# A change to a kernel

A Trainium2 kernel in Tile for eight cores. Each change is traced through the code before it is run; then its result is given, and at the end why.

## The inputs

From the reference program:

~~~python
D_MODEL = 1024
BATCH = 1
SEQ = 512
DEPTH = 2
N_META = 16
CHUNK = 64
PAD = CHUNK - N_META
N_MIXERS = 2
RMS_EPS = 1e-6
RET_HEADS = 4
RET_DK = 256
RET_DV = 512
RET_QK = RET_HEADS * RET_DK
RET_V = RET_HEADS * RET_DV
RET_IN = 2 * RET_QK + 2 * RET_V
ROPE_BASE = 10000.0
DN_HEADS = 8
DN_DK = 128
DN_DV = 256
DN_QK = DN_HEADS * DN_DK
DN_V = DN_HEADS * DN_DV
DN_CONV_CH = 2 * DN_QK + DN_V
DN_IN = DN_CONV_CH + DN_V + 2 * DN_HEADS
CONV_K = 4
FFN_HIDDEN = ((8 * D_MODEL + 3 * 256 - 1) // (3 * 256)) * 256
N_RET_LAYERS = (DEPTH + 1) // 2
N_DN_LAYERS = DEPTH // 2
kernel_name = "hybrid_retention_gated_deltanet_meta"
_drawn_inputs = setup_float32
def setup_float32(seed: int = 0) -> dict:
    key = jax.random.key(0)
    ks = jax.random.split(key, 20)
    f32 = jnp.float32
    nrm = lambda k, shape, fan_in: jax.random.normal(k, shape, f32) * (fan_in ** -0.5)
    gain = lambda k, shape: 1.0 + 0.02 * jax.random.normal(k, shape, f32)
    dt = jnp.exp(jax.random.uniform(ks[9], (N_DN_LAYERS, DN_HEADS), f32)
                 * (math.log(0.1) - math.log(0.001)) + math.log(0.001))
    return {
        "x": jax.random.normal(ks[0], (BATCH, SEQ, D_MODEL), f32),
        "meta_tokens": jax.random.normal(ks[1], (N_META, D_MODEL), f32),
        "mix_norm_w": gain(ks[2], (DEPTH, D_MODEL)),
        "ffn_norm_w": gain(ks[3], (DEPTH, D_MODEL)),
        "ret_w_in": nrm(ks[4], (N_RET_LAYERS, D_MODEL, RET_IN), D_MODEL),
        "ret_gn_w": gain(ks[5], (N_RET_LAYERS, RET_DV)),
        "ret_w_out": nrm(ks[6], (N_RET_LAYERS, RET_V, D_MODEL), RET_V),
        "dn_w_in": nrm(ks[7], (N_DN_LAYERS, D_MODEL, DN_IN), D_MODEL),
        "dn_conv_w": nrm(ks[8], (N_DN_LAYERS, CONV_K, DN_CONV_CH), CONV_K),
        "dn_a_log": jnp.log(jax.random.uniform(ks[10], (N_DN_LAYERS, DN_HEADS), f32, 1.0, 16.0)),
        "dn_dt_bias": dt + jnp.log(-jnp.expm1(-dt)),
        "dn_norm_w": gain(ks[11], (N_DN_LAYERS, DN_DV)),
        "dn_w_out": nrm(ks[12], (N_DN_LAYERS, DN_V, D_MODEL), DN_V),
        "ffn_w_gate": nrm(ks[13], (DEPTH, D_MODEL, FFN_HIDDEN), D_MODEL),
        "ffn_w_up": nrm(ks[14], (DEPTH, D_MODEL, FFN_HIDDEN), D_MODEL),
        "ffn_w_down": nrm(ks[15], (DEPTH, FFN_HIDDEN, D_MODEL), FFN_HIDDEN),
        "final_norm_w": gain(ks[16], (D_MODEL,)),
    }
def setup_float32(seed=0):
    import zlib
    import numpy as np
    out = dict(_drawn_inputs(seed))
    spreads = {}
    factors = {'ffn_norm_w': 3.005, 'ret_gn_w': 3.975, 'dn_norm_w': 6.46, 'final_norm_w': 2.86}
    for name, (base, spread) in spreads.items():
        noise = np.random.default_rng([zlib.crc32(name.encode()), seed]).standard_normal(out[name].shape)
        drawn = base * np.exp(spread * noise) if base else spread * noise
        out[name] = __import__('jax').numpy.asarray(drawn.astype(out[name].dtype))
    for name, factor in factors.items():
        out[name] = (out[name] * factor).astype(out[name].dtype)
    return out
def setup_inputs():
    return {k: jnp.asarray(v).astype(jnp.bfloat16) for k, v in setup_float32(0).items()}
~~~

## The kernel

This version passes the check below. Parts that the changes do not touch are left out, as marked.

~~~python
import ml_dtypes
import numpy as np
import concourse.bass as bass
import concourse.tile as tile
from concourse import mybir
F32 = mybir.dt.float32
BF16 = mybir.dt.bfloat16
F16 = mybir.dt.float16
ALU = mybir.AluOpType
ACT = mybir.ActivationFunctionType
AX = mybir.AxisListType
P = 128
D = 1024
NTOK = 528
C = 88
G = 3
T = 2 * C
NCH = 6
EPS = 1e-6
GROUPS = [list(range(8))]
ORDER = "0424343441431304042001303030123010112110310132301322011201222132002012333100201200011222313331312122222000103131202102012010200031211101012301102333201202310201220102102120012010120312023310210021201120121212120120242021120010021211321112002222211100041202212012022401"
def input_shard_spec():
    w8 = ("core_a", "core_b", "hbm")
    return {
        "ret_w_out": (None, None, w8),
        "dn_w_out": (None, None, w8),
        "ffn_w_gate": (None, None, w8),
        "ffn_w_up": (None, None, w8),
        "ffn_w_down": (None, None, w8),
        "ffn_norm_w": (None, w8),
        "final_norm_w": (w8,),
        "dn_a_log": (None, w8),
        "dn_dt_bias": (None, w8),
    }
def _tables():
# ... lines 36 to 63 left out
def kernel(tc, ins, outs):
# ... lines 65 to 75 left out
    with ExitStack() as es:
        E = mybir.EngineType
        es.enter_context(tc.manual_schedule(engines={E.PE, E.DVE, E.Activation, E.Pool}))
        _Build(tc, ins, outs, consts, es).run()
class _Clock:
    LAT = 180.0
    def __init__(self):
        self.free = {"PE": 0.0, "DVE": 0.0, "ACT": 0.0, "POOL": 0.0, "DMA": 0.0}
        self.wrote = {}
        self.last = 0.0
    @staticmethod
    def key(ap):
        return ap.tensor.name
    def send(self, src, dst, nbytes):
        go = max(self.free["POOL"], self.wrote[src][1] + self.LAT) + 50
        self.free["POOL"] = go
        self.free["DMA"] = max(self.free["DMA"], go + 370) + (nbytes * 2.85 if nbytes > 64 else 16)
        arrived = self.free["DMA"] + 350
        self.wrote[dst] = ("DMA", arrived)
        return arrived
    def load(self, after, dst, ns):
        pass
    def store(self, src, ns):
        pass
    def op(self, eng, cost, reads, writes):
        t = self.free[eng]
        for k in reads:
            e, w = self.wrote.get(k, (eng, 0.0))
            t = max(t, w if e == eng else w + self.LAT)
        end = t + cost
        self.free[eng] = end
        for k in writes:
            self.wrote[k] = (eng, end)
        self.last = max(self.last, end)
        return end
def _free(ap):
    n = 1
    for d in ap.shape[1:]:
        n *= d
    return n
class _Engine:
    def __init__(self, clk, name, eng):
        self._clk, self._name, self._eng = clk, name, eng
    def __getattr__(self, op):
        fn = getattr(self._eng, op)
        clk, name = self._clk, self._name
        def call(*args, **kw):
            aps = [a for a in list(args) + list(kw.values()) if hasattr(a, "tensor")]
            out = kw.get("out", args[0] if args else None)
            reads = [clk.key(a) for a in aps if a is not out]
            writes = [clk.key(out)] + ([clk.key(kw["accum_out"])] if "accum_out" in kw else [])
            n = _free(out) if op != "tensor_reduce" else max(_free(a) for a in aps)
            if name == "DVE":
                half = op == "tensor_tensor" and all(a.dtype in (BF16, F16) for a in aps)
                rate = {"tensor_copy": 0.26 if out.dtype == F16 else 1.05, "tensor_tensor_scan": 1.93}.get(op, 1.05)
                cost = 62 + n * (0.52 if half else rate) + (60 if op == "scalar_tensor_tensor" else 0)
            elif name == "ACT":
                cost = 100 + 0.7 * n + (80 if hasattr(kw.get("scale", 1), "tensor") else 0)
            else:
                cost = 660 if kw.get("op") == ALU.pow else 90 + 2.3 * n
            clk.op(name, cost, reads, writes)
            ins_ = fn(*args, **kw)
# ... lines 138 to 141 left out
class _Build:
    def __init__(self, tc, ins, outs, consts, es):
        self.tc, self.nc, self.ins, self.out = tc, tc.nc, ins, outs[0]
        self.clk = _Clock()
        self.V = _Engine(self.clk, "DVE", tc.nc.vector)
        self.A = _Engine(self.clk, "ACT", tc.nc.scalar)
# ... lines 148 to 150 left out
        pool = lambda name, bufs, **kw: es.enter_context(tc.tile_pool(name=name, bufs=bufs, **kw))
        self.cp = pool("const", 1)
        self.wp = pool("weights", 1)
        self.rp = pool("recv", 1)
        self.st = pool("state", 1)
        self.lane = pool("lane", 1)
        self.tmp = pool("tmp", 2)
        self.sm = pool("small", 4)
        self.psp = pool("psp", 6, space=bass.MemoryType.PSUM)
        self.pop = pool("pop", 1, space=bass.MemoryType.PSUM)
    def u(self, pool, shape, dt, name):
        return pool.tile(shape, dt, name=name, tag=name)
    def L(self, g, shape, dt, name, slot=None):
        return self.lane.tile(shape, dt, name=f"{name}{g}", tag=f"{slot or name}_{g}")
    def X(self, shape, dt, name):
        return self.tmp.tile(shape, dt, name=name, tag=name)
    def S(self, shape, name, dt=F32):
        return self.sm.tile(shape, dt, name=name, tag=name)
    def PS(self, shape, name, dt=F32):
        return self.psp.tile(shape, dt, name=name, tag="ps")
    def mm(self, out, lhsT, rhs, start, stop):
        per = 4 if rhs.dtype == F32 else 1
        self.clk.op(
            "PE", max(_free(out), 40) * per / 2.1 + 4, [_Clock.key(lhsT), _Clock.key(rhs)], [_Clock.key(out)]
        )
        self.nc.tensor.matmul(out, lhsT, rhs, start=start, stop=stop)
    def tp(self, out, src, ident):
        self.clk.op("PE", _free(out) / 2.1 + 4, [_Clock.key(src)], [_Clock.key(out)])
        self.nc.tensor.transpose(out, src, ident)
    def load(self):
        nc, ins, u = self.nc, self.ins, self.u
        cp, wp = self.cp, self.wp
        rope_d, dec_d, f32_d, f16_d, bf_d, sel_d = self.consts
        ld = nc.sync.dma_start
        def late(ns, **kw):
            last, key = self.clk.last_dve
            self.hold(ld(**kw), last)
            self.clk.load(key, _Clock.key(kw["out"]), ns)
        la = nc.scalar.dma_start
        xall = wp.tile([C, NCH, D], BF16, name="xall", tag="late")
        x2d = ins["x"][0]
        pid = nc.sync.partition_id()
        head = nc.sync.snap(pid // 2)
        hpar = nc.sync.snap(pid % 2)
        la(out=xall[0:16, 0, :], in_=ins["meta_tokens"][:, :])
        la(out=xall[16:C, 0, :], in_=x2d[0:72, :])
        bfc = u(cp, [P, 2 * P], BF16, "bfc")
        nc.gpsimd.dma_start(out=bfc[:], in_=bf_d[:, :])
        la(out=xall[:, 1:2, :], in_=x2d[72:160, :].rearrange("(c p) d -> p c d", p=C))
        self.ident, self.ones = bfc[:, 0:P], bfc[:, P:2 * P]
        self.xall = xall
        rows0 = u(cp, [8, P], BF16, "rows0")
        nc.gpsimd.dma_start(out=rows0[:], in_=ins["mix_norm_w"][0].rearrange("(k p) -> k p", p=P))
        self.rows0 = rows0
        wr = ins["ret_w_in"][0].rearrange("(k p) c -> p k c", p=P)
        win = {i: wp.tile([P, 8, 256], BF16, name=f"win{i}", tag=f"win{i}") for i in (0, 2, 3)}
        self.win = win
        ld(out=win[0][:], in_=wr[:, :, bass.ds(head * 256 + hpar * 1024, 256)])
        ld(out=win[2][:], in_=wr[:, :, bass.ds(pid * 256 + 2048, 256)])
        ld(out=xall[:, 2:4, :], in_=x2d[160:336, :].rearrange("(c p) d -> p c d", p=C))
        ropet = u(cp, [P, 2, NTOK], F16, "ropet")
        ld(out=ropet[:], in_=rope_d[:, :].rearrange("p (a t) -> p a t", a=2))
        ld(out=win[3][:], in_=wr[:, :, bass.ds(pid * 256 + 4096, 256)])
        ld(out=xall[:, 4:6, :], in_=x2d[336:512, :].rearrange("(c p) d -> p c d", p=C))
        self.ropet = ropet
        self.slot = nc.vector.snap(nc.vector.partition_id() // 2 * 2)
        def load_misc():
            dect = u(cp, [C, C + NTOK], F32, "dect")
            late(657, out=dect[:], in_=dec_d[bass.ds(head, 1)].rearrange("a p x -> (a p) x"))
            self.dect = dect
            sel = u(cp, [P, 8], F32, "sel")
            late(56, out=sel[:], in_=sel_d[bass.ds(pid, 1), :].rearrange("a x -> (a x)").partition_broadcast(P))
            self.sel = sel
        def load_rows():
            rows = u(cp, [24, P], BF16, "rows")
            late(
                112, out=rows[4:6, :],
# ... lines 228 to 241 left out
        def load_consts():
            f32c = u(cp, [P, 2 * C], F32, "f32c")
            late(273, out=f32c[:], in_=f32_d[:, :])
            f16c = u(cp, [C, 5, C], F16, "f16c")
            late(235, out=f16c[:], in_=f16_d[:, :].rearrange("p (a t) -> p a t", a=5))
            self.f16c = f16c
            self.ident32, self.strict_u = f32c[0:C, 0:C], f32c[0:C, C:2 * C]
        def load_xmine():
            xmine = u(cp, [C, NCH, P], BF16, "xmine")
            late(25, out=xmine[0:16, 0, :], in_=ins["meta_tokens"][:, bass.ds(pid * P, P)])
            late(110, out=xmine[16:C, 0, :], in_=x2d[0:72, bass.ds(pid * P, P)])
            late(
                700, out=xmine[:, 1:6, :], in_=x2d[72:512, bass.ds(pid * P, P)].rearrange("(c p) d -> p c d", p=C)
            )
            self.xmine = xmine
        self.wout, self.wgu, self.wdn = [], [], []
        def load_out(l, key, hf):
            if hf == 0:
                self.wout.append(u(wp, [P, 16, P], BF16, f"wout{l}"))
            late(
                800,
                out=self.wout[l][:, 8 * hf:8 * hf + 8, :].rearrange("p (r a) c -> p r (a c)", a=2),
                in_=ins[key][0, 1024 * hf:1024 * hf + 1024].rearrange("(r p a) c -> p r (a c)", p=P, a=2),
            )
        def load_gu(l, i):
            if i == 0:
                self.wgu.append(wp.tile([P, 8, 2, 352], BF16, name=f"wgu{l}", tag="wgu0" if l == 0 else "late"))
            src = ins["ffn_w_up" if i // 2 else "ffn_w_gate"][l].rearrange("(k p) c -> p k c", p=P)
            k = slice(4 * (i % 2), 4 * (i % 2) + 4)
            late(1095, out=self.wgu[l][:, k, i // 2, :], in_=src[:, k, :])
        def load_dn(l, i):
            if i == 0:
                self.wdn.append(u(wp, [P, 8, 3, P], BF16, f"wdn{l}"))
            d = self.wdn[l]
            src = ins["ffn_w_down"][l].rearrange("(r q) c -> q r c", q=352)
            if i < 2:
                r = slice(4 * i, 4 * i + 4)
                late(
                    800,
                    out=d[:, r, 0:2, :].rearrange("p r a c -> p r (a c)"),
                    in_=src[0:256, r].rearrange("(p a) r c -> p r a c", a=2),
                )
            else:
                late(1100, out=d[0:96, :, 2, :], in_=src[256:352])
        wd = ins["dn_w_in"][0].rearrange("(k p) c -> p k c", p=P)
        def load_ba():
            wba = u(wp, [P, 8, 2], BF16, "wba")
            late(450, out=wba[:, :, 0:1], in_=wd[:, :, bass.ds(pid + 6144, 1)])
            late(450, out=wba[:, :, 1:2], in_=wd[:, :, bass.ds(pid + 6152, 1)])
            self.wba = wba
        def load_dn_in(i, hf):
            if hf == 0:
                self.wdq.append(wp.tile([P, 8, 2, P], BF16, name=f"wdq{i}", tag=f"win{i}"))
# ... lines 295 to 304 left out
        self.wdq = []
        def parts(key, need, n, step):
            return [(key if i == n - 1 else None, need if i == 0 else None, lambda i=i: step(i)) for i in range(n)]
        self.first_loads = [
# ... lines 309 to 314 left out
        self.late_loads = [
# ... lines 316 to 320 left out
            ("wba", None, load_ba),
            ("cdiag0", None, lambda: self.conv_diag(0)),
            ("cdiag1", None, lambda: self.conv_diag(1)),
            *parts(("wout", 1), None, 2, lambda i: load_out(1, "dn_w_out", i)),
            *parts(("wgu", 1), "xall", 4, lambda i: load_gu(1, i)),
            *parts(("wdn", 1), None, 3, lambda i: load_dn(1, i)),
        ]
    def setup(self):
        nc, u, cp, rp, st = self.nc, self.u, self.cp, self.rp, self.st
        nh = u(cp, [P, 8], F32, "neghalf")
        self.V.memset(nh[:], -0.5)
        ph = u(cp, [P, 8], F32, "poshalf")
        self.V.memset(ph[:], 0.5)
        self.neghalf, self.poshalf = nh, ph
        self.ones32 = u(cp, [C, P], F32, "ones32")
        self.V.memset(self.ones32[:], 1.0)
        self.zeros = u(cp, [P, C], F32, "zeros")
        self.V.memset(self.zeros[:], 0.0)
        self.hres = [u(st, [P, T], F32, f"h{g}") for g in range(G)]
        self.hs = [u(st, [P, T + 2], BF16, f"hs{g}") for g in range(G)]
        self.hd = [u(st, [P, 3, T], BF16, f"hd{g}") for g in range(G)]
        for g in range(G):
            self.V.memset(self.hs[g][:, T:T + 2], 0.0)
            self.V.memset(self.hd[g][96:P, 2, :], 0.0)
        self.zb = u(cp, [P, P], BF16, "zb")
        self.V.memset(self.zb[:], 0.0)
        self.pot = [self.pop.tile([P, 512], F32, name=f"pot{i}", tag=f"pot{i}") for i in range(2)]
        self.qkr = u(st, [P, 2, 2, NTOK], F16, "qkr")
        self.vall = u(st, [C, NCH, 256], F16, "vall")
        self.cin = u(st, [P, 4, 3 + NTOK], BF16, "cin")
        self.V.memset(self.cin[:, :, 0:3], 0.0)
        self.s32 = u(st, [P, 256], F32, "s32")
        self.V.memset(self.s32[:], 0.0)
        self.A.copy(self.s32[0:1, 0:1], self.s32[0:1, 0:1])
        sbf = u(st, [P, 256], BF16, "sbf0")
        self.V.memset(sbf[:], 0.0)
        self.cur = sbf
        self.colw = u(cp, [P, 24], F32, "colw")
        self.colw0 = u(cp, [P, 8], F32, "colw0")
        self.cdiag = u(cp, [P, 16, P], BF16, "cdiag")
        self.rv_s = [u(rp, [C, 8, 2], F32, f"rvs{g}") for g in range(G)]
        rv_h = [u(rp, [P, 8, T + 2], BF16, f"rvh_{g}") for g in range(G)]
        self.rv_h = [rv_h] * 4
        self.rv_f = [u(rp, [P, 8, 3, T], BF16, f"rvf_{g}") for g in range(G)]
        self.rv_o = [t[:, :, 0:2, :] for t in self.rv_f]
        shared = [t[:] for t in self.rv_s + rv_h + self.rv_f]
        self.cc = self.es.enter_context(
            self.tc.collective(replica_groups=GROUPS, shared_outs=shared, sems=10 * G)
        )
        self.sem_i = 0
        self.done = {}
    def columns(self):
        nc, u, cp = self.nc, self.u, self.cp
        colw = self.colw
        ps = self.PS([P, 24], "ps_rows", BF16)
        nc.tensor.transpose(ps[:], self.rows[:], self.ident[0:24, 0:24])
        self.V.tensor_copy(colw[:], ps[:])
# ... lines 378 to 387 left out
    def conv_diag(self, half):
        for j in range(8 * half, 8 * half + 8):
            self.V.tensor_scalar(
                self.cdiag[:, j, :], self.ident, self.colw[:, 8 + j:9 + j], None, op0=ALU.mult
            )
    def gather(self, dst, src):
        s = self.cc.sems[self.sem_i]
        self.sem_i += 1
        pat = {2: "R p a -> S p R a", 3: "R p a b -> S p R a b"}[len(src.shape)]
        inc = self.cc.remote_dma_broadcast_einops(dst, src, remote_sem=s, repeat=pat)
        self.cc.wait_inc(s, inc, acquire=[dst])
        self.arrive = self.clk.send(_Clock.key(src), _Clock.key(dst), _free(src) * (2 if src.dtype == BF16 else 4))
    def flag(self, key):
        self.done[key] = 1
    def hold(self, dma, other):
        self.tc.add_manual_dep(
            dma.ins, other.ins.name,
            mybir.DependencyInfo(mybir.DependencyClass.Sync, mybir.DependencyReason.DATA),
            reason="keeps the DMA queues short while the exchanges run",
        )
    def b2(self, ap, n=C):
        return ap.unsqueeze(1).to_broadcast([C, 2, n])
    def rsqrt(self, dst, src, n, mul, eps, nm):
        t = self.S([C, n], nm + "_t")
        self.V.tensor_scalar(t[:], src, mul, eps, op0=ALU.mult, op1=ALU.add)
        self.Q.tensor_tensor(dst, t[:], self.neghalf[0:C, 0:n], op=ALU.pow)
    def diag(self, g, col):
        dg = self.L(g, [C, 2, C], BF16, "dg")
        self.V.tensor_tensor(
            dg[:], self.b2(self.ident[0:C, 0:C]), col.unsqueeze(2).to_broadcast([C, 2, C]), op=ALU.mult
        )
        return dg
    def bcast_rows(self, dg, nm):
        pb = self.PS([P, T], nm + "_pb")
        for c in range(2):
            self.mm(pb[:, c * C:(c + 1) * C], self.ones[0:C, :], dg[:, c, :], True, True)
        return pb
    def proj(self, w, xn, nm):
        ps = self.PS([P, 2, T], "pj_" + nm)
        for m in range(2):
            for k in range(8):
                self.mm(ps[:, m, :], w(k, m), xn[:, k, :], k == 0, k == 7)
            if m == 0:
                yield "go"
        return ps
    def silu2(self, ps, out):
        t = self.X([P, 2, T], BF16, "th")
        tt = t[0:ps.shape[0], 0:ps.shape[1], :] if len(ps.shape) == 3 else t[0:ps.shape[0], 0, :]
        self.A.activation(tt, ps, ACT.Tanh, scale=0.5)
        self.V.scalar_tensor_tensor(out, tt, 1.0, ps, op0=ALU.add, op1=ALU.mult)
    def squares(self, g, src):
        n = src.shape[1]
        sq = self.L(g, [P, 2, T], BF16, "sq")
        self.A.activation(sq[:, 0:n, :], src, ACT.Square)
        return sq[:, 0:n, :]
    def sq_cols(self, sq, nm):
        n = sq.shape[1]
        pc = self.PS([C, 2], "pc_" + nm)
        for c in range(2):
            for m in range(n):
                self.mm(pc[:, c:c + 1], sq[:, m, c * C:(c + 1) * C], self.ones[:, 0:1], m == 0, m == n - 1)
        return pc
    def gate_mul(self, g, po, sg, gw):
        og = self.L(g, [P, 2, T], F32, "og")
        for m in range(2):
            self.V.scalar_tensor_tensor(
                og[:, m, :], po[:, m, :], gw[:, m:m + 1], sg[:, m, :], op0=ALU.mult, op1=ALU.mult
            )
        return og
    def gate_send(self, g, og, dg):
        pb = self.bcast_rows(dg, "or")
        snd = self.L(g, [P, 2, T], BF16, "osend")
        self.V.tensor_tensor(
            snd[:], og[:], pb[:].unsqueeze(1).to_broadcast([P, 2, T]), op=ALU.mult
        )
        self.gather(self.rv_o[g], snd[:])
    def out_psum(self, i):
        return self.pot[i % 2][:, 0:2 * T].rearrange("p (m t) -> p m t", m=2)
    def pulses(self):
        while True:
            for _ in range(4):
                self.nc.tensor.matmul(self.pot[0][:, 384:512], self.zb[:], self.zb[:], start=True, stop=True)
            yield
    def wait_for(self, key):
        while key not in self.done:
            yield "poll"
    def x_scale(self, g):
        ss = self.S([C, 2], "ss0")
        for c in range(2):
            junk = self.X([C, D], BF16, "junk")
            self.A.activation(junk[:], self.xall[:, 2 * g + c, :], ACT.Square, accum_out=ss[:, c:c + 1])
        s = self.L(g, [C, 2], F32, "s0")
        self.rsqrt(s[:], ss[:], 2, 1.0 / D, EPS, "n0")
        return s, self.L(g, [C, 2, C], BF16, "xdg")
    def x_diag(self, s, dg):
        self.V.tensor_tensor(
            dg[:], self.b2(self.ident[0:C, 0:C]), s[:].unsqueeze(2).to_broadcast([C, 2, C]), op=ALU.mult
        )
    def x_cols(self, g, right):
        xn = self.L(g, [P, 8, T], BF16, "xn")
        for hf in range(2):
            for c in range(2):
# ... lines 490 to 497 left out
                self.V.tensor_tensor(
                    xn[:, 4 * hf:4 * hf + 4, c * C:(c + 1) * C], pt[:],
                    self.colw0[:, 4 * hf:4 * hf + 4].unsqueeze(2).to_broadcast([P, 4, C]), op=ALU.mult,
                )
        if g == G - 1:
            self.flag("xall")
        return xn
    def rope(self, x, dst, g):
        cs = self.ropet[:, 0, g * T:(g + 1) * T].unsqueeze(1).to_broadcast([P, 2, T])
        sn = self.ropet[:, 1, g * T:(g + 1) * T].unsqueeze(1).to_broadcast([P, 2, T])
        a = self.X([P, 2, T], F16, "ra")
        b = self.X([P, 2, T], F16, "rb")
        self.V.tensor_tensor(a[:], x[:], cs, op=ALU.mult)
        self.V.tensor_tensor(b[:], x[:], sn, op=ALU.mult)
        self.V.tensor_tensor(dst[:, 0, :], a[:, 0, :], b[:, 1, :], op=ALU.subtract)
        self.V.tensor_tensor(dst[:, 1, :], a[:, 1, :], b[:, 0, :], op=ALU.add)
    def stage_a0(self, g):
        nc, win, qkr, vall = self.nc, self.win, self.qkr, self.vall
        raw = g == 0
        yield ("at", [3300, 7900, 11300][g])
        if raw:
            xn = self.x_cols(g, lambda c: self.ident[0:C, 0:C])
            s, dg = self.x_scale(g)
# ... lines 521 to 525 left out
        yield ("at", 5300)
        pq = (yield from self.proj(lambda k, m: win[0][:, k, m * P:(m + 1) * P], xn, "q"))
        if raw:
            self.x_diag(s, dg)
            pb = self.bcast_rows(dg, "xb")
            sb = self.L(g, [P, T], F32, "sb", "eg")
            self.A.copy(sb[:], pb[:])
            row = sb[:].unsqueeze(1).to_broadcast([P, 2, T])
        rx = self.X([P, 2, T], F16, "rx")
        if raw:
            self.V.tensor_tensor(rx[:], pq[:], row, op=ALU.mult)
        else:
            self.A.copy(rx[:], pq[:])
        snd = self.L(g, [P, 2, T], BF16, "osend")
        self.rope(rx, snd[:].bitcast(F16), g)
        self.gather(self.rv_o[g], snd[:])
        if g == G - 1:
            self.flag(("win", 0))
        yield ("at", 6700)
        pv = self.PS([C, 2, 256], "pv")
        for c in range(2):
            for k in range(8):
                self.mm(pv[:, c, :], xn[:, k, c * C:(c + 1) * C], win[2][:, k, :], k == 0, k == 7)
            if c == 0:
                yield "go"
        if raw:
            for c in range(2):
                self.A.activation(vall[:, c, :], pv[:, c, :], ACT.Copy, scale=s[:, c:c + 1])
        else:
            self.A.copy(vall[:, 2 * g:2 * g + 2, :], pv[:])
        if g == G - 1:
            self.flag(("win", 2))
        yield ("at", 10200)
        sg = self.L(g, [P, 2, T], BF16, "sg")
        pg = (yield from self.proj(lambda k, m: win[3][:, k, m::2], xn, "g"))
        if raw:
            gs = self.L(g, [P, 2, T], BF16, "gs0", "cvv")
            self.V.tensor_tensor(gs[:], pg[:], row, op=ALU.mult)
            pg = gs
        self.silu2(pg[:], sg[:])
        if g == G - 1:
            self.flag(("win", 3))
        yield
        self.V.tensor_copy(
            qkr[:, :, :, g * T:(g + 1) * T],
            self.rv_o[g][:, bass.ds(self.slot, 2), :, :].bitcast(F16),
        )
# ... lines 573 to 613 left out
        sq = self.squares(g, po)
        self.flag("columns")
        yield
        yield from self.wait_for("colw")
        pc = self.sq_cols(sq, "o0")
        cs = self.S([C, 2], "ocs")
# ... lines 620 to 626 left out
        )
        tot = self.S([C, 2], "otot")
        self.V.tensor_reduce(tot[:], tm[:].rearrange("p r c -> p c r"), axis=AX.X, op=ALU.add)
        r = self.S([C, 2], "orr")
        self.rsqrt(r[:], tot[:], 2, 1.0 / 512, EPS, "on")
        dg = self.diag(g, r[:])
        yield
        self.gate_send(g, og, dg)
        yield
    def post(self, g, pm, wcol, e):
        nc, hres, snd = self.nc, self.hres, self.hs[g]
        self.V.tensor_tensor(hres[g][:], pm[:], hres[g][:], op=ALU.add)
        sq = self.squares(g, hres[g][:].unsqueeze(1))
        self.A.activation(snd[:, 0:T], hres[g][:], ACT.Copy, scale=wcol)
        yield
        pc = self.sq_cols(sq, "h")
        self.V.tensor_copy(snd[0:C, T:T + 2], pc[:])
        self.gather(self.rv_h[e][g][:], snd[:])
    def scale_col(self, g, e):
        rv = self.rv_h[e][g]
        tot = self.S([C, 2], "ntot")
        self.V.tensor_reduce(
            tot[:], rv[0:C, :, T:T + 2].rearrange("p r c -> p c r"), axis=AX.X, op=ALU.add
        )
        s = self.S([C, 2], "ns")
        self.rsqrt(s[:], tot[:], 2, 1.0 / D, EPS, "nn")
        return s
    def norm_in(self, g, e):
        s = self.scale_col(g, e)
        dg = self.diag(g, s[:])
        yield
        pb = self.bcast_rows(dg, "nb")
        sb = self.X([P, T], BF16, "sb")
        self.A.copy(sb[:], pb[:])
        xn = self.L(g, [P, 8, T], BF16, "xn")
        self.V.tensor_tensor(
            xn[:], self.rv_h[e][g][:, :, 0:T], sb[:].unsqueeze(1).to_broadcast([P, 8, T]), op=ALU.mult
        )
        yield
        return xn
    def stage_b(self, l, g):
        nc = self.nc
# ... lines 669 to 675 left out
        pm = self.PS([P, T], "pmb")
# ... lines 677 to 681 left out
        yield
    def gate_half(self, g, pg, sb, name):
        p, n = pg.shape[0], _free(pg) // T
        shape = [p, n, T]
        row = sb[0:p, :].unsqueeze(1).to_broadcast(shape)
        gs = self.L(g, shape, BF16, name + "g", "cvv")
        self.V.tensor_tensor(gs[:], pg, row, op=ALU.mult)
        th = self.X(shape, BF16, name + "t")
        self.A.activation(th[:], gs[:], ACT.Tanh, scale=0.5)
        sg = self.X(shape, BF16, name + "s")
        self.A.activation(sg[:], th[:], ACT.Copy, scale=0.5, bias=0.5)
        return gs, sg, row
    def stage_c(self, l, g):
        yield from self.wait_for(("wgu", l))
        w, hd, rv = self.wgu[l], self.hd[g], self.rv_h[2 * l][g]
        xr = rv[:, :, 0:T]
        s = self.scale_col(g, 2 * l)
        dg = self.diag(g, s[:])
        pg = (yield from self.proj(lambda k, m: w[:, k, 0, m:256:2], xr, "fg"))
        yield "go"
        pb = self.bcast_rows(dg, "nb")
        sb = self.L(g, [P, T], F32, "sb", "eg")
        self.A.copy(sb[:], pb[:])
        pu = (yield from self.proj(lambda k, m: w[:, k, 1, m:256:2], xr, "fu"))
        gs, sg, row = self.gate_half(g, pg[:], sb, "fa")
        us = self.L(g, [P, 2, T], BF16, "us", "cqk")
        self.V.tensor_tensor(us[:], pu[:], row, op=ALU.mult)
        self.V.tensor_tensor(gs[:], gs[:], sg[:], op=ALU.mult)
        self.V.tensor_tensor(hd[:, 0:2, :], gs[:], us[:], op=ALU.mult)
        yield "go"
        p2 = self.PS([96, 2, T], "f2")
        for u_ in range(2):
            for k in range(8):
                self.mm(p2[:, u_, :], w[:, k, u_, 256:352], xr[:, k, :], k == 0, k == 7)
            if u_ == 0:
                yield "go"
        n2 = self.X([96, 2, T], BF16, "n2")
        self.V.tensor_tensor(n2[:], p2[:], sb[0:96, :].unsqueeze(1).to_broadcast([96, 2, T]), op=ALU.mult)
        t2 = self.X([96, T], BF16, "t2")
        self.A.activation(t2[:], n2[:, 0, :], ACT.Tanh, scale=0.5)
        s2 = self.X([96, T], BF16, "s2")
        self.A.activation(s2[:], t2[:], ACT.Copy, scale=0.5, bias=0.5)
        a2 = self.X([96, T], BF16, "a2")
        self.V.tensor_tensor(a2[:], n2[:, 0, :], n2[:, 1, :], op=ALU.mult)
        self.V.tensor_tensor(hd[0:96, 2, :], a2[:], s2[:], op=ALU.mult)
        self.gather(self.rv_f[g][:], hd[:])
        yield
    def stage_d(self, l, g):
        yield from self.wait_for(("wdn", l))
        pm = self.PS([P, T], "pmd")
        i = 0
        for r in range(8):
            for m in range(3):
                kk = P if m < 2 else 96
                self.mm(pm[:], self.wdn[l][0:kk, r, m, :], self.rv_f[g][0:kk, r, m, :], i == 0, i == 23)
                i += 1
            if r in (2, 5):
                yield "go"
        yield from self.post(g, pm, self.colw[:, 0:1] if l == 0 else self.colw[:, 3:4], 2 * l + 1)
        yield
    def stage_a1(self, g):
        nc, L, S, PS, b2, mm = self.nc, self.L, self.S, self.PS, self.b2, self.mm
        wdq, cin = self.wdq, self.cin
        xn = yield from self.norm_in(g, 1)
        for key in (("wdq", 0), ("wdq", 1), ("wdq", 2), "wba", "consts"):
            yield from self.wait_for(key)
        p0 = (yield from self.proj(lambda k, m: wdq[0][:, k, m, :], xn, "qk"))
        self.A.copy(cin[:, 0:2, 3 + g * T:3 + (g + 1) * T], p0[:])
        pba = PS([C, 2, 2], "pba")
# ... lines 751 to 782 left out
        def conv(pr, dst):
            pcv = PS([P, 2, T], "pcv")
            for m in range(2):
                for t in range(4):
                    j = 2 * pr + m
                    mm(pcv[:, m, :], self.cdiag[:, 4 * j + t, :], cin[:, j, g * T + t:g * T + t + T], t == 0, t == 3)
            self.silu2(pcv[:], dst[:])
# ... lines 790 to 792 left out
        sq = self.squares(g, qk[:])
# ... lines 794 to 825 left out
        nt = L(g, [C, 2, 2, C], F16, "nt")
# ... lines 827 to 843 left out
        self.A.copy(nn[:], ptn[:])
        def masked(eng, src, k, nm):
            o = L(g, [C, 2, C], F16, "mk_" + nm)
            eng.tensor_tensor(o[:], src, b2(self.f16c[:, k, :]), op=ALU.mult)
            return o
# ... lines 849 to 865 left out
        def square(a, at, i):
            pp = PS([C, 2, 2, C], "pp")
            for c in range(2):
                mm(pp[:, c, 0, :], at(c), a(c), True, True)
                mm(pp[:, c, 1, :], a(c), at(c), True, True)
            pn = L(g, [C, 2, 2, C], F16, f"pn{i}")
            self.A.copy(pn[:], pp[:])
            return pn
        def grow(lt, rhs, add, slot, both=True):
            y, x = add
            py = PS([C, 2, C], "py")
# ... lines 877 to 953 left out
        sq = self.squares(g, po)
        og = self.gate_mul(g, po, sg, self.dnh)
        yield "go"
        pc = self.sq_cols(sq, "o1")
# ... lines 958 to 965 left out
        yield
    def stage_out(self, g):
        nc, out = self.nc, self.out
        rv = self.rv_h[3][g]
        s = self.scale_col(g, 3)
        yield "go"
        for c in range(2):
            ch = 2 * g + c
            pt = self.PS([C, 8, P], "pto", BF16)
            for k in range(8):
                self.tp(pt[:, k, :], rv[:, k, c * C:(c + 1) * C], self.ident)
            if c == 0:
                ob = self.L(g, [C, D], BF16, "ob", "xn")
            elif g < 2:
                ob = self.X([C, D], BF16, "junk")
            else:
                ob = self.st.tile([C, D], BF16, name="obl", tag="qkr")
            self.V.tensor_scalar(
                ob[:, 0:512], pt[:, 0:4, :].rearrange("p a b -> p (a b)"), s[:, c:c + 1], None, op0=ALU.mult
            )
            self.A.activation(
                ob[:, 512:1024], pt[:, 4:8, :].rearrange("p a b -> p (a b)"), ACT.Copy, scale=s[:, c:c + 1]
            )
            self.clk.store(_Clock.key(ob[:]), 524)
            if ch == 0:
                nc.sync.dma_start(out=out[0, 0:72, :], in_=ob[16:C, :])
            else:
                o0 = ch * C - 16
                nc.sync.dma_start(out=out[0, o0:o0 + C, :], in_=ob[:])
        yield
    def group(self, g):
        yield
        yield from self.stage_a0(g)
        for l in range(2):
            if l == 1:
                yield from self.stage_a1(g)
            yield from self.stage_b(l, g)
            yield from self.stage_c(l, g)
            yield from self.stage_d(l, g)
        yield from self.stage_out(g)
# ... lines 1006 to 1049 left out
~~~

## The check

Each version is built for the chip and then run in the instruction-level simulator with its race detector on. The run must end, and the outputs must be finite and agree with the reference within bounds. A version can fail by a data race, a semaphore race, a deadlock, NaN or inf, wrong values, a read of memory that it has not written, or a refusal by the build. The simulator fills memory that was never written with NaN and refuses most reads of bytes that still belong to an earlier tile. Tile gives a tile its slot at its first write; tiles of one tag take their slots in the order in which the code first writes them, while other ready work may be reordered; a deadlock over slots is found when the kernel is built.

## Change 1, to the kernel above

~~~diff
--- before.py
+++ after.py
@@ -18,14 +18,12 @@
 NCH = 6
 EPS = 1e-6
 GROUPS = [list(range(8))]
-ORDER = "0424343441431304042001303030123010112110310132301322011201222132002012333100201200011222313331312122222000103131202102012010200031211101012301102333201202310201220102102120012010120312023310210021201120121212120120242021120010021211321112002222211100041202212012022401"
+ORDER = "302444444400033310403333312014001204111021011033202021221023312131203020321210001221001303221121113100022033221301120120300000310102220321010211112012022220310213023012021010102012010323101213212401201421212012121342144201202023212010010220120141211122222000110110222121102022"
 def input_shard_spec():
     w8 = ("core_a", "core_b", "hbm")
     return {
         "ret_w_out": (None, None, w8),
         "dn_w_out": (None, None, w8),
-        "ffn_w_gate": (None, None, w8),
-        "ffn_w_up": (None, None, w8),
         "ffn_w_down": (None, None, w8),
         "ffn_norm_w": (None, w8),
         "final_norm_w": (w8,),
@@ -128,6 +126,8 @@
             if name == "DVE":
                 half = op == "tensor_tensor" and all(a.dtype in (BF16, F16) for a in aps)
                 rate = {"tensor_copy": 0.26 if out.dtype == F16 else 1.05, "tensor_tensor_scan": 1.93}.get(op, 1.05)
+                if op == "tensor_scalar" and out.dtype == BF16:
+                    rate = 0.26
                 cost = 62 + n * (0.52 if half else rate) + (60 if op == "scalar_tensor_tensor" else 0)
             elif name == "ACT":
                 cost = 100 + 0.7 * n + (80 if hasattr(kw.get("scale", 1), "tensor") else 0)
@@ -162,8 +162,8 @@
         return pool.tile(shape, dt, name=name, tag=name)
     def L(self, g, shape, dt, name, slot=None):
         return self.lane.tile(shape, dt, name=f"{name}{g}", tag=f"{slot or name}_{g}")
-    def X(self, shape, dt, name):
-        return self.tmp.tile(shape, dt, name=name, tag=name)
+    def X(self, shape, dt, name, tag=None):
+        return self.tmp.tile(shape, dt, name=name, tag=tag or name)
     def S(self, shape, name, dt=F32):
         return self.sm.tile(shape, dt, name=name, tag=name)
     def PS(self, shape, name, dt=F32):
@@ -192,6 +192,7 @@
         pid = nc.sync.partition_id()
         head = nc.sync.snap(pid // 2)
         hpar = nc.sync.snap(pid % 2)
+        hid = nc.sync.snap(pid * 19 // 7 * 128)
         la(out=xall[0:16, 0, :], in_=ins["meta_tokens"][:, :])
         la(out=xall[16:C, 0, :], in_=x2d[0:72, :])
         bfc = u(cp, [P, 2 * P], BF16, "bfc")
@@ -213,6 +214,7 @@
         ld(out=win[3][:], in_=wr[:, :, bass.ds(pid * 256 + 4096, 256)])
         ld(out=xall[:, 4:6, :], in_=x2d[336:512, :].rearrange("(c p) d -> p c d", p=C))
         self.ropet = ropet
+        self.id16 = u(cp, [P, P], F16, "id16")
         self.slot = nc.vector.snap(nc.vector.partition_id() // 2 * 2)
         def load_misc():
             dect = u(cp, [C, C + NTOK], F32, "dect")
@@ -265,24 +267,33 @@
             )
         def load_gu(l, i):
             if i == 0:
-                self.wgu.append(wp.tile([P, 8, 2, 352], BF16, name=f"wgu{l}", tag="wgu0" if l == 0 else "late"))
+                self.wgu.append(wp.tile([P, 8, 2, 384], BF16, name=f"wgu{l}", tag="wgu0" if l == 0 else "late"))
             src = ins["ffn_w_up" if i // 2 else "ffn_w_gate"][l].rearrange("(k p) c -> p k c", p=P)
             k = slice(4 * (i % 2), 4 * (i % 2) + 4)
-            late(1095, out=self.wgu[l][:, k, i // 2, :], in_=src[:, k, :])
+            late(1190, out=self.wgu[l][:, k, i // 2, :], in_=src[:, k, bass.ds(hid, 384)])
         def load_dn(l, i):
             if i == 0:
                 self.wdn.append(u(wp, [P, 8, 3, P], BF16, f"wdn{l}"))
             d = self.wdn[l]
-            src = ins["ffn_w_down"][l].rearrange("(r q) c -> q r c", q=352)
-            if i < 2:
-                r = slice(4 * i, 4 * i + 4)
+            src = ins["ffn_w_down"][l]
+            def rows(r0, n, q0, q1):
+                first = 19 * r0 // 7 * P
+                v = src[first:first + 384 * n]
+                return v.rearrange("(r q) c -> q r c", q=384)[q0:q1]
+            def pair(ns, r0, n):
                 late(
-                    800,
-                    out=d[:, r, 0:2, :].rearrange("p r a c -> p r (a c)"),
-                    in_=src[0:256, r].rearrange("(p a) r c -> p r a c", a=2),
+                    ns,
+                    out=d[:, r0:r0 + n, 0:2, :].rearrange("p r a c -> p r (a c)"),
+                    in_=rows(r0, n, 0, 256).rearrange("(p a) r c -> p r a c", a=2),
                 )
+            if i == 0:
+                pair(200, 0, 1)
+                pair(600, 1, 3)
+            elif i == 1:
+                pair(800, 4, 4)
             else:
-                late(1100, out=d[0:96, :, 2, :], in_=src[256:352])
+                late(400, out=d[:, 1:3, 2, :], in_=rows(1, 2, 256, 384))
+                late(800, out=d[:, 4:8, 2, :], in_=rows(4, 4, 256, 384))
         wd = ins["dn_w_in"][0].rearrange("(k p) c -> p k c", p=P)
         def load_ba():
             wba = u(wp, [P, 8, 2], BF16, "wba")
@@ -327,6 +338,8 @@
         ]
     def setup(self):
         nc, u, cp, rp, st = self.nc, self.u, self.cp, self.rp, self.st
+        self.zb = u(cp, [P, P], BF16, "zb")
+        self.V.memset(self.zb[:], 0.0)
         nh = u(cp, [P, 8], F32, "neghalf")
         self.V.memset(nh[:], -0.5)
         ph = u(cp, [P, 8], F32, "poshalf")
@@ -341,9 +354,6 @@
         self.hd = [u(st, [P, 3, T], BF16, f"hd{g}") for g in range(G)]
         for g in range(G):
             self.V.memset(self.hs[g][:, T:T + 2], 0.0)
-            self.V.memset(self.hd[g][96:P, 2, :], 0.0)
-        self.zb = u(cp, [P, P], BF16, "zb")
-        self.V.memset(self.zb[:], 0.0)
         self.pot = [self.pop.tile([P, 512], F32, name=f"pot{i}", tag=f"pot{i}") for i in range(2)]
         self.qkr = u(st, [P, 2, 2, NTOK], F16, "qkr")
         self.vall = u(st, [C, NCH, 256], F16, "vall")
@@ -359,11 +369,11 @@
         self.colw0 = u(cp, [P, 8], F32, "colw0")
         self.cdiag = u(cp, [P, 16, P], BF16, "cdiag")
         self.rv_s = [u(rp, [C, 8, 2], F32, f"rvs{g}") for g in range(G)]
-        rv_h = [u(rp, [P, 8, T + 2], BF16, f"rvh_{g}") for g in range(G)]
-        self.rv_h = [rv_h] * 4
+        self.rv_t = [u(rp, [P, 8, 2 * P + 2], BF16, f"rvh_{g}") for g in range(G)]
+        self.rv_h = [t[:, :, 0:T + 2] for t in self.rv_t]
         self.rv_f = [u(rp, [P, 8, 3, T], BF16, f"rvf_{g}") for g in range(G)]
         self.rv_o = [t[:, :, 0:2, :] for t in self.rv_f]
-        shared = [t[:] for t in self.rv_s + rv_h + self.rv_f]
+        shared = [t[:] for t in self.rv_s + self.rv_t + self.rv_f]
         self.cc = self.es.enter_context(
             self.tc.collective(replica_groups=GROUPS, shared_outs=shared, sems=10 * G)
         )
@@ -474,8 +484,8 @@
     def x_scale(self, g):
         ss = self.S([C, 2], "ss0")
         for c in range(2):
-            junk = self.X([C, D], BF16, "junk")
-            self.A.activation(junk[:], self.xall[:, 2 * g + c, :], ACT.Square, accum_out=ss[:, c:c + 1])
+            junk = self.cdiag[0:C, 8 * c:8 * c + 8, :].rearrange("p a b -> p (a b)")
+            self.A.activation(junk, self.xall[:, 2 * g + c, :], ACT.Square, accum_out=ss[:, c:c + 1])
         s = self.L(g, [C, 2], F32, "s0")
         self.rsqrt(s[:], ss[:], 2, 1.0 / D, EPS, "n0")
         return s, self.L(g, [C, 2, C], BF16, "xdg")
@@ -505,8 +515,8 @@
     def rope(self, x, dst, g):
         cs = self.ropet[:, 0, g * T:(g + 1) * T].unsqueeze(1).to_broadcast([P, 2, T])
         sn = self.ropet[:, 1, g * T:(g + 1) * T].unsqueeze(1).to_broadcast([P, 2, T])
-        a = self.X([P, 2, T], F16, "ra")
-        b = self.X([P, 2, T], F16, "rb")
+        a = self.X([P, 2, T], F16, "ra", "fat")
+        b = self.X([P, 2, T], F16, "rb", "fas")
         self.V.tensor_tensor(a[:], x[:], cs, op=ALU.mult)
         self.V.tensor_tensor(b[:], x[:], sn, op=ALU.mult)
         self.V.tensor_tensor(dst[:, 0, :], a[:, 0, :], b[:, 1, :], op=ALU.subtract)
@@ -531,7 +541,7 @@
             sb = self.L(g, [P, T], F32, "sb", "eg")
             self.A.copy(sb[:], pb[:])
             row = sb[:].unsqueeze(1).to_broadcast([P, 2, T])
-        rx = self.X([P, 2, T], F16, "rx")
+        rx = self.X([P, 2, T], F16, "rx", "n2")
         if raw:
             self.V.tensor_tensor(rx[:], pq[:], row, op=ALU.mult)
         else:
@@ -542,24 +552,26 @@
         if g == G - 1:
             self.flag(("win", 0))
         yield ("at", 6700)
-        pv = self.PS([C, 2, 256], "pv")
-        for c in range(2):
-            for k in range(8):
-                self.mm(pv[:, c, :], xn[:, k, c * C:(c + 1) * C], win[2][:, k, :], k == 0, k == 7)
-            if c == 0:
-                yield "go"
+        pv = (yield from self.proj(lambda k, m: win[2][:, k, m * P:(m + 1) * P], xn, "v"))
+        vf = self.L(g, [P, 2, T], F16, "vf", "cvv")
         if raw:
-            for c in range(2):
-                self.A.activation(vall[:, c, :], pv[:, c, :], ACT.Copy, scale=s[:, c:c + 1])
+            self.V.tensor_copy(self.id16[:], self.ident)
+            self.V.tensor_tensor(vf[:], pv[:], row, op=ALU.mult)
         else:
-            self.A.copy(vall[:, 2 * g:2 * g + 2, :], pv[:])
+            self.A.copy(vf[:], pv[:])
+        yield "go"
+        pvt = self.PS([C, 2, 2, P], "pvt", F16)
+        for c in range(2):
+            for m in range(2):
+                self.tp(pvt[:, c, m, :], vf[:, m, c * C:(c + 1) * C], self.id16[:])
+        self.A.copy(vall[:, 2 * g:2 * g + 2, :], pvt[:].rearrange("p c m q -> p c (m q)"))
         if g == G - 1:
             self.flag(("win", 2))
         yield ("at", 10200)
         sg = self.L(g, [P, 2, T], BF16, "sg")
         pg = (yield from self.proj(lambda k, m: win[3][:, k, m::2], xn, "g"))
         if raw:
-            gs = self.L(g, [P, 2, T], BF16, "gs0", "cvv")
+            gs = self.L(g, [P, 2, T], BF16, "gs0", "cqk")
             self.V.tensor_tensor(gs[:], pg[:], row, op=ALU.mult)
             pg = gs
         self.silu2(pg[:], sg[:])
@@ -633,6 +645,22 @@
         yield
         self.gate_send(g, og, dg)
         yield
+    def post_out(self, g, pm):
+        hres = self.hres[g]
+        self.V.tensor_tensor(hres[:], pm[:], hres[:], op=ALU.add)
+        hw = self.X([P, T], BF16, "hw", "t2")
+        self.A.activation(hw[:], hres[:], ACT.Copy, scale=self.colw[:, 3:4])
+        sq = self.squares(g, hres[:].unsqueeze(1))
+        yield
+        pt = self.PS([C, 2, P], "pto", BF16)
+        for c in range(2):
+            self.tp(pt[:, c, :], hw[:, c * C:(c + 1) * C], self.ident)
+        pc = self.sq_cols(sq, "h")
+        snd = self.L(g, [C, 2 * P + 2], BF16, "tsend", "nt")
+        self.A.copy(snd[:, 0:2 * P], pt[:].rearrange("p a b -> p (a b)"))
+        self.V.tensor_copy(snd[:, 2 * P:], pc[:])
+        self.gather(self.rv_t[g][0:C], snd[:])
+        yield
     def post(self, g, pm, wcol, e):
         nc, hres, snd = self.nc, self.hres, self.hs[g]
         self.V.tensor_tensor(hres[g][:], pm[:], hres[g][:], op=ALU.add)
@@ -641,18 +669,15 @@
         yield
         pc = self.sq_cols(sq, "h")
         self.V.tensor_copy(snd[0:C, T:T + 2], pc[:])
-        self.gather(self.rv_h[e][g][:], snd[:])
-    def scale_col(self, g, e):
-        rv = self.rv_h[e][g]
+        self.gather(self.rv_h[g], snd[:])
+    def scale_col(self, parts):
         tot = self.S([C, 2], "ntot")
-        self.V.tensor_reduce(
-            tot[:], rv[0:C, :, T:T + 2].rearrange("p r c -> p c r"), axis=AX.X, op=ALU.add
-        )
+        self.V.tensor_reduce(tot[:], parts.rearrange("p r c -> p c r"), axis=AX.X, op=ALU.add)
         s = self.S([C, 2], "ns")
         self.rsqrt(s[:], tot[:], 2, 1.0 / D, EPS, "nn")
         return s
     def norm_in(self, g, e):
-        s = self.scale_col(g, e)
+        s = self.scale_col(self.rv_h[g][0:C, :, T:T + 2])
         dg = self.diag(g, s[:])
         yield
         pb = self.bcast_rows(dg, "nb")
@@ -660,7 +685,7 @@
         self.A.copy(sb[:], pb[:])
         xn = self.L(g, [P, 8, T], BF16, "xn")
         self.V.tensor_tensor(
-            xn[:], self.rv_h[e][g][:, :, 0:T], sb[:].unsqueeze(1).to_broadcast([P, 8, T]), op=ALU.mult
+            xn[:], self.rv_h[g][:, :, 0:T], sb[:].unsqueeze(1).to_broadcast([P, 8, T]), op=ALU.mult
         )
         yield
         return xn
@@ -693,9 +718,9 @@
         return gs, sg, row
     def stage_c(self, l, g):
         yield from self.wait_for(("wgu", l))
-        w, hd, rv = self.wgu[l], self.hd[g], self.rv_h[2 * l][g]
+        w, hd, rv = self.wgu[l], self.hd[g], self.rv_h[g]
         xr = rv[:, :, 0:T]
-        s = self.scale_col(g, 2 * l)
+        s = self.scale_col(rv[0:C, :, T:T + 2])
         dg = self.diag(g, s[:])
         pg = (yield from self.proj(lambda k, m: w[:, k, 0, m:256:2], xr, "fg"))
         yield "go"
@@ -709,35 +734,35 @@
         self.V.tensor_tensor(gs[:], gs[:], sg[:], op=ALU.mult)
         self.V.tensor_tensor(hd[:, 0:2, :], gs[:], us[:], op=ALU.mult)
         yield "go"
-        p2 = self.PS([96, 2, T], "f2")
+        p2 = self.PS([P, 2, T], "f2")
         for u_ in range(2):
             for k in range(8):
-                self.mm(p2[:, u_, :], w[:, k, u_, 256:352], xr[:, k, :], k == 0, k == 7)
+                self.mm(p2[:, u_, :], w[:, k, u_, 256:384], xr[:, k, :], k == 0, k == 7)
             if u_ == 0:
                 yield "go"
-        n2 = self.X([96, 2, T], BF16, "n2")
-        self.V.tensor_tensor(n2[:], p2[:], sb[0:96, :].unsqueeze(1).to_broadcast([96, 2, T]), op=ALU.mult)
-        t2 = self.X([96, T], BF16, "t2")
+        n2 = self.X([P, 2, T], BF16, "n2")
+        self.V.tensor_tensor(n2[:], p2[:], sb[:].unsqueeze(1).to_broadcast([P, 2, T]), op=ALU.mult)
+        t2 = self.X([P, T], BF16, "t2")
         self.A.activation(t2[:], n2[:, 0, :], ACT.Tanh, scale=0.5)
-        s2 = self.X([96, T], BF16, "s2")
+        s2 = self.X([P, T], BF16, "s2")
         self.A.activation(s2[:], t2[:], ACT.Copy, scale=0.5, bias=0.5)
-        a2 = self.X([96, T], BF16, "a2")
+        a2 = self.X([P, T], BF16, "a2")
         self.V.tensor_tensor(a2[:], n2[:, 0, :], n2[:, 1, :], op=ALU.mult)
-        self.V.tensor_tensor(hd[0:96, 2, :], a2[:], s2[:], op=ALU.mult)
+        self.V.tensor_tensor(hd[:, 2, :], a2[:], s2[:], op=ALU.mult)
         self.gather(self.rv_f[g][:], hd[:])
         yield
     def stage_d(self, l, g):
         yield from self.wait_for(("wdn", l))
         pm = self.PS([P, T], "pmd")
-        i = 0
-        for r in range(8):
-            for m in range(3):
-                kk = P if m < 2 else 96
-                self.mm(pm[:], self.wdn[l][0:kk, r, m, :], self.rv_f[g][0:kk, r, m, :], i == 0, i == 23)
-                i += 1
-            if r in (2, 5):
+        tiles = [(r, m) for r in range(8) for m in range(2 if r in (0, 3) else 3)]
+        for i, (r, m) in enumerate(tiles):
+            self.mm(pm[:], self.wdn[l][:, r, m, :], self.rv_f[g][:, r, m, :], i == 0, i == 21)
+            if i in (7, 14):
                 yield "go"
-        yield from self.post(g, pm, self.colw[:, 0:1] if l == 0 else self.colw[:, 3:4], 2 * l + 1)
+        if l == 1:
+            yield from self.post_out(g, pm)
+            return
+        yield from self.post(g, pm, self.colw[:, 0:1], 1)
         yield
     def stage_a1(self, g):
         nc, L, S, PS, b2, mm = self.nc, self.L, self.S, self.PS, self.b2, self.mm
@@ -966,32 +991,19 @@
         yield
     def stage_out(self, g):
         nc, out = self.nc, self.out
-        rv = self.rv_h[3][g]
-        s = self.scale_col(g, 3)
+        rv = self.rv_t[g]
+        s = self.scale_col(rv[0:C, :, 2 * P:])
         yield "go"
         for c in range(2):
             ch = 2 * g + c
-            pt = self.PS([C, 8, P], "pto", BF16)
-            for k in range(8):
-                self.tp(pt[:, k, :], rv[:, k, c * C:(c + 1) * C], self.ident)
-            if c == 0:
-                ob = self.L(g, [C, D], BF16, "ob", "xn")
-            elif g < 2:
-                ob = self.X([C, D], BF16, "junk")
-            else:
-                ob = self.st.tile([C, D], BF16, name="obl", tag="qkr")
-            self.V.tensor_scalar(
-                ob[:, 0:512], pt[:, 0:4, :].rearrange("p a b -> p (a b)"), s[:, c:c + 1], None, op0=ALU.mult
-            )
-            self.A.activation(
-                ob[:, 512:1024], pt[:, 4:8, :].rearrange("p a b -> p (a b)"), ACT.Copy, scale=s[:, c:c + 1]
-            )
+            ob = self.L(g, [C, 8, P], BF16, f"ob{c}", ["xn", "osend"][c])
+            self.V.tensor_scalar(ob[:], rv[0:C, :, c * P:(c + 1) * P], s[:, c:c + 1], None, op0=ALU.mult)
             self.clk.store(_Clock.key(ob[:]), 524)
             if ch == 0:
-                nc.sync.dma_start(out=out[0, 0:72, :], in_=ob[16:C, :])
+                nc.sync.dma_start(out=out[0, 0:72, :], in_=ob[16:C].rearrange("p a b -> p (a b)"))
             else:
                 o0 = ch * C - 16
-                nc.sync.dma_start(out=out[0, o0:o0 + C, :], in_=ob[:])
+                nc.sync.dma_start(out=out[0, o0:o0 + C, :], in_=ob[:].rearrange("p a b -> p (a b)"))
         yield
     def group(self, g):
         yield
~~~

### Trace

1. Hunks in order.
 - `ORDER` replaced; gate/up specs removed; DVE cost rate; `X` takes a tag.
 - `hid` register; `id16` tile.
 - `wgu` 352→384 columns; `wdn` loads rebuilt.
 - `zb` memset moved up; `hd` pad memset removed.
 - `rv_t` (258 columns) with `rv_h` as its 178-column view.
 - `junk` becomes `cdiag`; `ra`,`rb`,`rx` go to tags `fat`,`fas`,`n2`.
 - V projection now transposes through `vf` and `pvt`; `gs0` moves to `cqk`.
 - New `post_out` with `hw` (tag `t2`) and `tsend` (slot `nt`); `scale_col` takes an AP.
 - `stage_c` uses 128 rows in its third tile; `stage_d` runs 22 tiles; `stage_out` sends rows directly, `ob1` in slot `osend`.

2. FFN split. FFN_HIDDEN = (8192+767)//768*256 = 11*256 = 2816, that is 22 tiles of 128. `pid * 19 // 7` for pid 0..7 gives 0, 2, 5, 8, 10, 13, 16, 19. Three tiles each cover 0-2, 2-4, 5-7, 8-10, 10-12, 13-15, 16-18, 19-21. Tile 2 appears on cores 0 and 1, tile 10 on cores 3 and 4. `2 if r in (0, 3) else 3` drops exactly the first copy of each: 24-2 = 22, and `i == 21` is the stop. No unit is counted twice or lost.
 The largest offset is 19*128 = 2432, and 2432+384 = 2816, within the unsharded width. The two removed shard specs are needed for that and are removed.

3. Are down rows matched to hidden units? `rows(0,1)` starts at 0; `rows(1,3)` starts at 256 and steps 384: 256, 640, 1024 = tiles 2, 5, 8. `rows(4,4)` starts at 1280: tiles 10, 13, 16, 19, ending at 2816. The first 256 units are loaded as `(p a)`, so partition p, half a is unit 2p+a; `w[:, k, 0, m:256:2]` gives the same. The third tile is plain, 256:384, both sides. `wdn[:, 0, 2]` and `wdn[:, 3, 2]` are never loaded; the `tiles` list never reads them. Closed.

4. Does dropping the `hd` memset expose unwritten bytes? `hd[:, 2, :]` is now written on all 128 partitions from `a2` and `s2`, both `[P, T]`, and `hd[:, 0:2, :]` before it. `p2` is `[P, 2, T]` F32, 1408 B, one bank; its rows come from `256:384`. The gather sends only written bytes.

5. V path. `proj` fills `ps[:, m, :]` with channels m*128+p. In group 0 `row` scales each token as `s` did. `vf` is F16 `[P,2,T]`; four transposes put `[88,128]` blocks in `pvt[:, c, m, :]`, F16, 1024 B. Output dtype equals input dtype, as the Trainium skill's PSUM page requires of transposes; its warning about 2-byte pairs closes because each run is 128 elements with unit step on a 4-byte boundary. `p c m q -> p c (m q)` puts channel m*128+q back in order. `id16` is F16 and full `[P,P]`.

6. Who writes `id16` before group 1 reads it? Only group 0's raw branch, on its seventh resume (initial yield, `at`, `at 5300`, `go`, `at 6700`, `go`, then the copy). If digits 0, 1, 2 name the groups, zeros in the new `ORDER` stand at positions 1, 7, 8, 9, 14, 16, 24; ones at 13 and 22 precede position 24. Group 1 has then made two of its eight or more resumes before its transposes. The time hints 3300 and 7900 point the same way. `run` is left out, so the digit meaning is inferred, but nothing printed contradicts it.

7. `cdiag` as scratch. `cdiag[0:C, 8c:8c+8, :]` is 8*128 = 1024 elements, matching D; allocated in `setup`. The real diagonals are all written by `conv_diag`, on all partitions and all 16 blocks. Could group 2's `x_scale` come after and destroy them? `cdiag0` sits in `late_loads` after `wba` and the left-out entries, which load `wdq` tiles in the `win` slots; group 2 flags those only after its own projections. The order within one list suggests `x_scale` is earlier; the deciding lines (316 to 320, `run`) are left out. ACT write against later DVE write is a tracked dependency of one tile, so no race.

8. Slots. `rx`, `ra`, `rb` are 704 B, equal to `n2`, `fat`, `fas`; all are consumed inside one step. `vf` in `cvv` is read by the transposes before `gate_half` reuses it; `gs0` in `cqk` is read by `silu2` at once. `osend` grows to 2048 B for `ob1`, whose earlier tenant was sent long before. `ob0` in `xn` (2816 B) follows `stage_a1`.
 `hw` in `t2` crosses one yield. Could a third `t2` write wait for its transposes? The pool has two buffers; `hw` is finished on ACT, and its transposes need PE to reach them and a free `ps` slot for `pt`, so a cycle needs an intervening PE operation, or a reader of a tile that holds a `ps` slot, that waits behind the blocked ACT write, within one step of that group. Nothing printed shows such a placement, though the full order is unseen.

9. Space. Growth per partition: 1024 (`wgu0`), 3840 (three `rv_t`), 256, 4032 (`osend`), total 9152. Savings: 4096 (`junk`), 4224 (three F16 tags twice). Net 832 B; the total cannot be formed. `late` is 8*2*384*2 = 12288 B, exactly `xall`.

10. Final exchange. `hw` is `[128,176]`; each `tp` yields `[88,128]`; `snd` holds 256 data columns and 2 sums, all written. `gather` uses the 2-D pattern into `rv_t[g][0:C]`, `[88,8,258]`. `stage_out` reads `rv[0:C, :, c*P:(c+1)*P]`, dimension r*128+p, which is D order; the sums are at `2 * P:`. The last gather overwrites columns 0:178 that `stage_c` read; a peer sends it only after its `stage_d` has read this core's `hd`, which is sent after those reads; `rv_t` is in `shared`, and the arrival is acquired through `acquire=[dst]` for the later reads. Sends per group remain ten with those in left-out lines, matching `sems=10 * G`: `post_out` replaces one `post`.

11. `rv_h[g]` is now an AP; `norm_in`, `stage_c`, `post` all changed from two indices to one, and no printed `rv_h[e][g]` remains. `pt` and `pc` are separate PSUM tiles, so the bank clears of a transpose cannot touch the sums. `tensor_scalar` reads SBUF bf16 with an fp32 `[C,1]` pointer: legal.

12. Weighing. Indices, layouts and owners all close. The riskiest new access is `id16` in group 1, closed by `self.V.tensor_copy(self.id16[:], self.ident)` early in `ORDER`; next is the `cdiag` scratch, closed by `conv_diag` rewriting every block later. Remaining doubt lies in the unseen scheduler and the `// 7` register expression. The forecast is a pass.

Verdict before the run: it passes the check (chance of passing: 79 in 100).

### Result

The version passed the check.

## Why change 1 passed

A near version produced NaN or inf:

~~~text
concourse.bass_interp.WorkerFailure: Worker process crashed during simulation: 2 (exit code 1), 4 (exit code 1), 5 (exit code 1)
Worker 2 raised bass_rust.NonfiniteError: tsend0_2785 has 3 nan elements, 0.013111888111888112%
(The other workers' errors are in this exception's `raised`, and on stderr.)
~~~

From that version to this one:

~~~diff
--- before.py
+++ after.py
@@ -370,5 +370,5 @@
         self.cdiag = u(cp, [P, 16, P], BF16, "cdiag")
         self.rv_s = [u(rp, [C, 8, 2], F32, f"rvs{g}") for g in range(G)]
-        self.rv_t = [u(rp, [P, 8, 2 * P + 4], BF16, f"rvh_{g}") for g in range(G)]
+        self.rv_t = [u(rp, [P, 8, 2 * P + 2], BF16, f"rvh_{g}") for g in range(G)]
         self.rv_h = [t[:, :, 0:T + 2] for t in self.rv_t]
         self.rv_f = [u(rp, [P, 8, 3, T], BF16, f"rvf_{g}") for g in range(G)]
@@ -657,7 +657,7 @@
             self.tp(pt[:, c, :], hw[:, c * C:(c + 1) * C], self.ident)
         pc = self.sq_cols(sq, "h")
-        snd = self.L(g, [C, 2 * P + 4], BF16, "tsend", "nt")
+        snd = self.L(g, [C, 2 * P + 2], BF16, "tsend", "nt")
         self.A.copy(snd[:, 0:2 * P], pt[:].rearrange("p a b -> p (a b)"))
-        self.V.tensor_copy(snd[:, 2 * P:].bitcast(F32), pc[:])
+        self.V.tensor_copy(snd[:, 2 * P:], pc[:])
         self.gather(self.rv_t[g][0:C], snd[:])
         yield
@@ -993,5 +993,5 @@
         nc, out = self.nc, self.out
         rv = self.rv_t[g]
-        s = self.scale_col(rv[0:C, :, 2 * P:].bitcast(F32))
+        s = self.scale_col(rv[0:C, :, 2 * P:])
         yield "go"
         for c in range(2):
~~~

The place where the near version broke is the pair of squared sums that travels in the bf16 tile `tsend`. This version writes `self.V.tensor_copy(snd[:, 2 * P:], pc[:])`: each F32 sum of squares becomes one finite bf16 number, and the tile is 2 * 128 + 2 = 258 columns wide. `scale_col` reads the same two columns per sender and adds the eight slices into the F32 tile `tot`, so only rounding of positive terms is lost.

The near version made the tile `2 * P + 4` wide and wrote `snd[:, 2 * P:].bitcast(F32)`. Every F32 sum then filled two bf16 elements. Its low half holds arbitrary mantissa bits, and when those look like an all-ones bf16 exponent the element reads as NaN or inf.

The message fits: `tsend0_2785 has 3 nan elements, 0.013111888111888112%`, and 3 / (88 * 260 = 22880) is that percentage. The message names the tile, not the columns, but the 256 data columns are written alike in the version that passed, and the high half of a finite F32 sum is not a bf16 NaN, so the three are low halves.

The percentage shows the deciding rule: the simulator counted bf16 elements, the dtype of the tile and of the `snd[:]` that `gather` sends, although an F32 view wrote the sums. The near version's own reader used `.bitcast(F32)`, so its sums may have been sound; on a chip, not run.

The trace in hindsight. The forecast was right, but the risk the near run exposes was never tested. Step 10 says only "256 data columns and 2 sums, all written"; it does not ask what the sums look like in a bf16 tile.

Step 6 is false in its count: "zeros in the new `ORDER` stand at positions 1, 7, 8, 9, 14, 16, 24; ones at 13 and 22". Seven fours follow `302`, so the zeros stand at 1, 10, 11, 12, 17, 19, 27 and the ones before 27 at 16 and 25. Two ones still precede the seventh zero.

Steps 6, 7, 8 and the ten sends of step 10 lean on left-out lines. The pass settles their doubts about `id16`, `cdiag` and `t2` for the simulator.

To carry over. When a change packs F32 values into a bf16 tile for sending, check what each 2-byte half looks like as bf16, since the simulator tested finiteness in that dtype here; writing converted bf16 values avoids it.
